# A change to a kernel

A Trainium2 kernel in Tile. Each change is traced through the code before it is run; then its result is given, and at the end why.

## The inputs

From the reference program:

~~~python
D_MODEL = 1024
BATCH = 1
SEQ = 2048
DEPTH = 1
HEAD_DIM = 64
MIX_WIDTH = D_MODEL
N_MIXERS = 4
HEADS_PER_MIXER = MIX_WIDTH // (N_MIXERS * HEAD_DIM)
GROUP_WIDTH = HEADS_PER_MIXER * HEAD_DIM
N_HEADS_TOTAL = N_MIXERS * HEADS_PER_MIXER
QUERY_BLOCK = 128
NUM_BUCKETS = 32
REL_MAX_DIST = 2048
DILATED_CONFIGS = ((128, 1), (512, 4), (2048, 16))
SWA_WINDOW = 128
SWA_KV_HEADS = HEADS_PER_MIXER // 2
DIFF_QK_DIM = HEAD_DIM // 2
CMP_LEN = 32
CMP_STRIDE = 16
CMP_HIDDEN = 256
SLC_BLOCK = 64
SLC_TOPK = 16
NSA_WINDOW = 512
NSA_BRANCHES = 3
RMS_EPS = 1e-6
NEG_INF = -1e30
FORCE_SELECT = 1e9
TINY = 1e-30
PROJ_SIZES = (
    GROUP_WIDTH, GROUP_WIDTH, GROUP_WIDTH,
    GROUP_WIDTH, SWA_KV_HEADS * HEAD_DIM, SWA_KV_HEADS * HEAD_DIM,
    GROUP_WIDTH, GROUP_WIDTH, GROUP_WIDTH,
    GROUP_WIDTH, HEAD_DIM, HEAD_DIM, HEAD_DIM, HEAD_DIM, HEAD_DIM, HEAD_DIM,
    HEADS_PER_MIXER * NSA_BRANCHES,
    MIX_WIDTH,
)
PROJ_WIDTH = sum(PROJ_SIZES)
def setup_inputs(seed: int = 0) -> dict:
    key = jax.random.key(seed)
    ks = jax.random.split(key, 15)
    nrm = lambda k, shape, sc: sc * jax.random.normal(k, shape, jnp.float32)
    return {
        'x': nrm(ks[0], (BATCH, SEQ, D_MODEL), 1.0),
        'rel_bias_table': nrm(ks[1], (NUM_BUCKETS, N_HEADS_TOTAL), 0.5),
        'norm_w': 1.0 + nrm(ks[2], (DEPTH, D_MODEL), 0.02),
        'w_in': nrm(ks[3], (DEPTH, D_MODEL, PROJ_WIDTH), D_MODEL ** -0.5),
        'w_out': nrm(ks[4], (DEPTH, MIX_WIDTH, D_MODEL), MIX_WIDTH ** -0.5),
        'qk_gain': 1.0 + nrm(ks[5], (DEPTH, 8, HEAD_DIM), 0.02),
        'qk_gain_diff': 1.0 + nrm(ks[6], (DEPTH, 2, DIFF_QK_DIM), 0.02),
        'attn_sinks': nrm(ks[7], (DEPTH, HEADS_PER_MIXER), 1.0),
        'diff_lambda': nrm(ks[8], (DEPTH, 4, DIFF_QK_DIM), 0.1),
        'diff_subln': 1.0 + nrm(ks[9], (DEPTH, HEAD_DIM), 0.02),
        'cmp_pos': nrm(ks[10], (DEPTH, 2, CMP_LEN, HEAD_DIM), 0.02),
        'cmp_w1': nrm(ks[11], (DEPTH, 2, CMP_LEN * HEAD_DIM, CMP_HIDDEN), (CMP_LEN * HEAD_DIM) ** -0.5),
        'cmp_b1': nrm(ks[12], (DEPTH, 2, CMP_HIDDEN), 0.02),
        'cmp_w2': nrm(ks[13], (DEPTH, 2, CMP_HIDDEN, HEAD_DIM), CMP_HIDDEN ** -0.5),
        'cmp_b2': nrm(ks[14], (DEPTH, 2, HEAD_DIM), 0.02),
    }
def setup_inputs(seed=0):
    import zlib
    import numpy as np
    out = dict(_drawn_inputs(seed))
    spreads = {}
    factors = {'norm_w': 5.385,
     'qk_gain': 8.0,
     'qk_gain_diff': 8.0,
     'attn_sinks': 8.0,
     'diff_lambda': 4.771,
     'diff_subln': 8.0,
     'cmp_pos': 8.0,
     'cmp_b1': 8.0,
     'cmp_b2': 8.0}
    for name, (base, spread) in spreads.items():
        noise = np.random.default_rng([zlib.crc32(name.encode()), seed]).standard_normal(out[name].shape)
        drawn = base * np.exp(spread * noise) if base else spread * noise
        out[name] = __import__('jax').numpy.asarray(drawn.astype(out[name].dtype))
    for name, factor in factors.items():
        out[name] = (out[name] * factor).astype(out[name].dtype)
    return out
~~~

## The kernel

This version passes the check below. Parts that the changes do not touch are left out, as marked.

~~~python
import math
from contextlib import ExitStack
import numpy as np
import concourse.bass as bass
import concourse.tile as tile
from concourse import mybir
from concourse._compat import with_exitstack
from concourse.masks import make_identity
F32 = mybir.dt.float32
F32R = mybir.dt.float32r
BF16 = mybir.dt.bfloat16
AF = mybir.ActivationFunctionType
OP = mybir.AluOpType
AX = mybir.AxisListType
S = 2048
D = 1024
# ... lines 17 to 19 left out
NEG = -1e30
BIG = 1e9
LOW = -3.0e38
# ... lines 23 to 78 left out
    add = np.where(forced, BIG, np.where(j > cur, NEG, 0.0)).astype(np.float32)
    sel = np.ascontiguousarray(add.reshape(NT, 128, 32)[8:].transpose(1, 0, 2))
    return _onehot(), blk, sel
def rev(t, hi, n):
    stop = hi - n
    return t[:, hi:(stop if stop >= 0 else None):-1]
@with_exitstack
def tile_hybrid_heads(ctx, tc, a):
    nc = tc.nc
    PE, V, A, G = nc.tensor, nc.vector, nc.scalar, nc.gpsimd
    sy = nc.sync
    ctx.enter_context(tc.manual_schedule())
    const = ctx.enter_context(tc.tile_pool(name="const", bufs=1))
    dram = ctx.enter_context(tc.tile_pool(name="dram", bufs=1, space=bass.MemoryType.DRAM))
# ... lines 93 to 101 left out
        def add(self, ready, f, split=False):
# ... lines 103 to 108 left out
    INF = 1e18
# ... lines 110 to 117 left out
    def op(eng, ns, after=0.0):
        T[eng] = max(T[eng], after) + ns
        return T[eng] + 120.0
# ... lines 121 to 126 left out
    def mv(dst, src, after=0.0):
        sy.dma_start(dst, src)
        T["SP"] = max(T["SP"], T["PE"], after) + 475.0
        run = 4.0 * min(dst.shape[-1], src.shape[-1])
        T["DMA"] = max(T["DMA"], T["SP"] + 650.0) + 4.0 * math.prod(dst.shape) / run * (4.7 + 0.0456 * run) / 16
        return T["DMA"] + 1900.0
# ... lines 133 to 146 left out
    def defer(ready, f):
        h = Later(ready, f)
        waiting.append(h)
        return h
    def urg():
        return max(urgent[0][0], at("pt"), free("th", 2) if urgent[0][2] else 0.0)
    def soon():
        return min([h.ready for h in waiting if h.f is not None] + [urg() for u in urgent[:1]] + [INF])
# ... lines 155 to 187 left out
    def free(tag, bufs):
        r = released.setdefault(tag, [])
        return r[len(r) - bufs] if len(r) >= bufs else 0.0
    def alloc(tag, bufs):
        r = released.setdefault(tag, [])
        while free(tag, bufs) == INF:
            force()
        t = free(tag, bufs)
        r.append(INF)
        return tag, len(r) - 1, t
    def release(h, t):
        released[h[0]][h[1]] = t
# ... lines 200 to 239 left out
    def drain(everything=False):
        poll()
        while everything and (waiting or urgent) or any(h.f is not None and not h.filler for h in waiting) or not all(u[3] for u in urgent):
            until = soon()
            while T["PE"] < until and fill_need() <= T["PE"]:
# ... lines 245 to 247 left out
    def drive(units, nbuf=3, depth=2, eager=lambda left: False):
# ... lines 249 to 258 left out
        while len(us) < len(units) or steps or tq or pq or cq:
            poll()
            while not steps and len(us) < len(units) and (
# ... lines 262 to 267 left out
            if pq and (not cq or pq[0][1] < len(us[pq[0][0]]["banks"]) - 1):
                k, bi = pq[0]
                r = max(us[k]["pready"].get(bi, INF), us[k].get("values", float)())
# ... lines 271 to 279 left out
            if fn < INF:
# ... lines 281 to 284 left out
            else:
                c = min(cand) if cand else (INF, 9)
# ... lines 287 to 293 left out
            elif c[1] == 1:
# ... lines 295 to 297 left out
                if bi == len(u["banks"]) - 1:
                    u.get("after", lambda: None)()
# ... lines 300 to 315 left out
    def turn_bank(u, bi):
        tr, rows, _ = u["banks"][bi]
        slot = take("pt")
        ps = ps_t.tile([128, 512], F32, name="pt")
        for x, src in enumerate(tr):
            PE.transpose(ps[:rows, x * 128:(x + 1) * 128], src(), ident)
# ... lines 322 to 325 left out
        u["split"][bi] = (ph, pl)
        A.activation(ph[:rows, :n], ps[:rows, :n], AF.Copy)
        e = op("ACT", av(n), e)
        def low():
            V.tensor_tensor(pl[:rows, :n], ps[:rows, :n], ph[:rows, :n], op=OP.subtract)
            e2 = op("DVE", vv(n), e)
            give(slot, e2)
            u["pready"][bi] = e2
        defer(e, low)
    def prods(u, bi):
        ph, pl = u["split"].pop(bi)
        _, rows, pr = u["banks"][bi]
# ... lines 338 to 343 left out
        for lhsT, c0, wd in pr:
            for x in (ph, pl):
                u["k"] += 1
                PE.matmul(u["po"][:, c0:c0 + wd], lhsT=lhsT(), rhs=x[:rows, col:col + wd],
# ... lines 348 to 350 left out
    def unit(pool, s1, banks, n, ready, close):
        return dict(pool=pool, s1=s1, banks=banks, n=n, ready=ready, close=close, split={}, pready={})
    def o_turn(ot, n, dst, wt=None):
        slot = take("pt")
        ps = ps_t.tile([128, 512], F32, name="pt")
# ... lines 356 to 367 left out
        give(slot, e)
        if wt is not None:
            G.tensor_tensor(dst, dst, wt.unsqueeze(2).broadcast_to([128, n, 64]), op=OP.mult)
            e = op("POOL", 147.0 + 1.67 * n * 64, e)
        return e
    def bc_row(src, n):
        return bass.AP(tensor=src.tensor, offset=src.offset, ap=[[0, 128], [1, n]])
# ... lines 375 to 381 stand in the diff
    re = const.tile([128, NT], F32, name="re")
    gains = const.tile([128, 9], F32, name="gains")
# ... lines 384 to 389 stand in the diff
    GROUPS = {"C": [0, 0, 4, 4], "A": [1, 1, 5, 5], "B": [2, 2, 6], "D": [3, 3, 7, None]}
    fvec = dram.tile([16, LB], F32, name="fvec")
    TQ = {g: dram.tile([256, 2, S], F32, name="tq" + g) for g in "CDAB"}
    TK = {g: dram.tile([KROWS[g], 2, S], F32, name="tk" + g) for g in "CDAB"}
    TC = [dram.tile([128, 16, 128], F32, name="tc%d" % i) for i in range(2)]
    VV = {g: dram.tile([S, VAT[g][1] * 128], F32, name="vv" + g) for g in "CDAB"}
    dg_d = dram.tile([S, 12], F32, name="dg_d")
    blk_d = dram.tile([32, S], F32, name="blk_d")
    gate_d = dram.tile([S, D], F32, name="gate_d")
# ... lines 399 to 405 left out
    def raw(t):
# ... lines 407 to 409 left out
        return mv(dst, bass.AP(tensor=v.tensor, offset=v.offset, ap=[[1, 128], [1, width]]))
    def constant_loads(bp):
        mv(gains, a["gains"])
        mv(post, a["cmp_pos"])
        mv(subln, bc_row(a["diff_subln"], 64))
        mv(sink, bc_row(a["attn_sinks"], 4))
        dl = bp.tile([128, 196], F32, name="dl")
        mv(dl[:, :128], bc_row(a["diff_lambda"], 128))
# ... lines 418 to 424 stand in the diff
        V.tensor_tensor(lp, dl4[:, :, 0, :], dl4[:, :, 1, :], op=OP.mult)
# ... lines 426 to 438 stand in the diff
                V.tensor_copy(tp[r, :], tb[r, :])
                if k < i:
                    V.tensor_tensor(tb[r, :], tb[r, :], tp[r, :], op=OP.subtract)
        e = 0.0
        oh = bp.tile([128, LB], BF16, name="oh")
        yield mv(oh, a["onehot"])
        for b0 in range(0, LB, 2048):
            m = min(2048, LB - b0)
            fs = bp.tile([16, 2048], F32, name="fs", bufs=2)
            for c0 in range(0, m, 512):
# ... lines 449 to 452 left out
                PE.matmul(ps[0:16, :n], lhsT=tp, rhs=oh[:, b0 + c0:b0 + c0 + n], start=True, stop=True)
# ... lines 454 to 458 left out
    wb = const.tile([128, 16 * WMAX], F32R, name="wb")
    px = ctx.enter_context(tc.tile_pool(name="px", bufs=2))
    progress = {}
    GORDER = "CDAB"
# ... lines 463 to 483 left out
    def split_soon(n, c):
        xt_ready[n, c] = INF
# ... lines 486 to 491 left out
    def weights(g, first=None):
# ... lines 493 to 495 left out
        for hf in range(2):
            for k in range(KT):
                wready[g, hf, k] = INF
        def load(i, after=0.0):
            hf, k = divmod(i, KT)
            lo, hi = CH[hf]
            if first:
                rw = first.tile([128, 512], F32, name="raw0", bufs=16)
            else:
                rw = px.tile([128, 512], F32, name="raw", bufs=4)
            e = mv(rw[:, :hi - lo], a["w_" + g][k][:, lo:hi], after)
            if (hf, k) in locked:
                parked[hf, k] = (e, lambda: split(i, rw, e))
            else:
                defer(e, lambda: split(i, rw, e))
        def split(i, rw, e):
            hf, k = divmod(i, KT)
            lo, hi = CH[hf]
            h, l = W[k]
            A.activation(h[:, lo:hi], rw[:, :hi - lo], AF.Copy, scale=nw[:, k:k + 1])
            e = op("ACT", av(hi - lo, 1), e)
            def low():
                V.scalar_tensor_tensor(l[:, lo:hi], rw[:, :hi - lo], nw[:, k:k + 1], h[:, lo:hi],
                                       op0=OP.mult, op1=OP.subtract)
                wready[g, hf, k] = op("DVE", vv(hi - lo) + 62.0, e)
                if i + depth < 2 * KT:
                    load(i + depth, wready[g, hf, k])
            defer(e, low)
        return load
    def project(g, first=None):
# ... lines 526 to 533 left out
        after = GORDER[GORDER.index(g) + 1:][:1]
        def row_scale(t):
            xr = first.tile([128, D], F32, name="xr", bufs=2)
            r = mv(xr, a["x"][t * 128:(t + 1) * 128, :])
            def go():
                sq = first.tile([128, D], F32, name="sqx", bufs=1)
                ss = px.tile([128, 2], F32, name="ssx")
                A.activation(sq, xr, AF.Square, accum_out=ss[:, 0:1])
# ... lines 542 to 544 left out
                G.tensor_tensor(rr[:, t:t + 1], ss[:, 0:1], expo[:, 0:1], op=OP.pow)
                op("POOL", 900.0, e)
            return defer(r, go)
        def evac_qk(t, ps, e, st, keep):
# ... lines 549 to 551 left out
            hs = alloc("sq", 1)
# ... lines 553 to 555 left out
            if g == "D":
                A.activation(st[:, nn:512], st[:, nn:512], AF.Copy, scale=rr[:, t:t + 1])
                op("ACT", av(128, 1))
            ss = px.tile([128, 16], F32, name="ss")
            def two():
# ... lines 561 to 563 left out
                e2 = op("DVE", vv(nn), e)
                release(hs, e2)
                V.tensor_scalar(ss[:, :nh], ss[:, :nh], 1.0 / dh, re[:, t:t + 1], op0=OP.mult, op1=OP.add)
                e2 = op("DVE", 130.0)
                G.tensor_tensor(ss[:, :nh], ss[:, :nh], expo[:, :nh], op=OP.pow)
                e3 = op("POOL", 190.0 * nh + 100.0, e2)
# ... lines 570 to 583 left out
        def values(t, ps, lo, e, then):
            rows = slice(t * 128, (t + 1) * 128)
            r1 = rr[:, t:t + 1]
            vp = ps[:, va - lo:ve - lo].rearrange("p (h d) -> p h d", d=64)
            hd = alloc("vst", 2)
# ... lines 589 to 591 left out
            def low():
                V.scalar_tensor_tensor(vs[:, :nv, 64:128], vp, r1, vs[:, :nv, 0:64], op0=OP.mult, op1=OP.subtract)
                e2 = op("DVE", vv(nv * 64) + 62.0, e)
# ... lines 595 to 600 left out
        def gates(t, ps, e):
            rows = slice(t * 128, (t + 1) * 128)
            e0 = max(ve, 512)
            hd = alloc("gst", 2)
            gt = px.tile([128, 420], F32, name="gst")
# ... lines 606 to 615 left out
        def turn(t3, j, gi, keep):
# ... lines 617 to 625 left out
            dst, r0 = TQ[g] if j < 2 else TK[g], j % 2 * 128
            def split(src, gc, e):
                hd = alloc("th", 2)
                th = px.tile([128, 512], F32R, name="th")
                tl = px.tile([128, 512], F32R, name="tl")
                A.activation(th, src, AF.Copy, scale=gc)
                e = op("ACT", av(512, 1), max(e, hd[2]))
                def low():
                    V.scalar_tensor_tensor(tl, src, gc, th, op0=OP.mult, op1=OP.subtract)
                    e2 = op("DVE", vv(512) + 62.0, e)
                    def go():
                        mv(dst[r0:r0 + 128, 0, s4], raw(th))
                        release(hd, mv(dst[r0:r0 + 128, 1, s4], raw(tl)))
                        stored_one("T", g, t3 // 4)
                    defer(e2, go)
                    give(slot, e2)
                defer(e, low)
# ... lines 643 to 645 left out
            def version(v, e):
                hd = alloc("sq", 1)
# ... lines 648 to 653 left out
                def go():
                    p = t3 // 4
                    e2 = mv(TC[v][:, :, p * 32:(p + 1) * 32], xs.rearrange("p (l c) -> p l c", l=16))
# ... lines 657 to 775 left out
    def give_row(h, t):
        rows, i, n = h
# ... lines 778 to 783 left out
    def row_steps(pool, store, qk, H, t, need, done):
        nk = (t + 1) * 128
        st = {}
        steps = []
        def chunk(ci, k0, n):
            if ci == 0:
                st["row"], st["h"] = store.take(nk)
                st["mx"] = pool.tile([128, 4], F32, name="mx", bufs=8)
# ... lines 792 to 801 left out
            if k0 + n == nk:
                nm = pool.tile([128, 1], F32, name="nm", bufs=8)
                V.tensor_reduce(nm, st["mx"][:, :ci + 1], AX.X, OP.max, negate=True)
# ... lines 805 to 823 left out
    def group_c():
      with tc.tile_pool(name="cs", bufs=1) as cs, tc.tile_pool(name="cw", bufs=2) as cw:
        H = cs.tile([128, S], F32, name="H")
# ... lines 827 to 854 left out
        def make(h, t0):
            rows, part, held = {}, {}, {}
            rt = {}
            den = cw.tile([128, 2, 2], F32, name="den", bufs=6)
# ... lines 859 to 914 left out
            def close(ot):
                O = cw.tile([128, 2, 64], F32, name="O")
# ... lines 917 to 921 left out
                def rest():
                    for i in range(2):
                        A.activation(sq, O[:, i], AF.Square, accum_out=ss[:, i:i + 1])
                    e2 = op("ACT", 2 * av(64, 1), e)
# ... lines 926 to 944 left out
    def compress(cm):
# ... lines 946 to 951 left out
        for ti in range(2):
# ... lines 953 to 966 left out
            def load(c):
                rw = cm.tile([128, 512], F32, name="raw", bufs=2)
# ... lines 969 to 976 left out
            for c in range(8):
                rw, e = raws[c]
# ... lines 979 to 1023 left out
        A.activation(sq, kc, AF.Square, accum_out=ss)
# ... lines 1025 to 1032 left out
        st = {}
# ... lines 1034 to 1050 left out
    def group_d():
      with tc.tile_pool(name="dk", bufs=1) as dk:
# ... lines 1053 to 1093 left out
        with tc.tile_pool(name="dq", bufs=1) as dq, tc.tile_pool(name="dw", bufs=2) as dw:
# ... lines 1095 to 1110 left out
            def win_unit(t):
# ... lines 1112 to 1115 left out
                def scores(h, c):
                    if h == 0 and c == 0:
# ... lines 1118 to 1120 left out
                        st["mx"] = dw.tile([128, 4, 2], F32, name="mxw")
                        st["nm"] = dw.tile([128, 4], F32, name="nmw")
                        st["den"] = dw.tile([128, 4], F32, name="denw", bufs=4)
                    if c == 0:
                        st[h] = dw.tile([128, 640], F32, name="pw%d" % h)
                    P = st[h]
# ... lines 1127 to 1137 left out
                    if c == nch - 1:
                        nm = st["nm"][:, h:h + 1]
                        V.tensor_reduce(nm, st["mx"][:, h, :nch], AX.X, OP.max, negate=True)
# ... lines 1141 to 1160 left out
        with tc.tile_pool(name="ds", bufs=1) as ds_:
          selT = ds_.tile([96, 8, 128], BF16, name="selT")
          VS = ds_.tile([128, 16, 128], F32R, name="VSs")
          H = ds_.tile([128, S], F32, name="Hs")
# ... lines 1165 to 1177 left out
          with tc.tile_pool(name="dc", bufs=2) as dw:
# ... lines 1179 to 1193 left out
            def cmp_unit(t):
                n = 32 * ((8 * t + 8 + 31) // 32)
                st = {}
                def scores():
# ... lines 1198 to 1205 left out
                    P = dw.tile([128, 4, 128], F32, name="pc4", bufs=6)
                    mx = dw.tile([128, 4], F32, name="mxc", bufs=8)
                    den = dw.tile([128, 4], F32, name="denc", bufs=8)
# ... lines 1209 to 1224 left out
                    def weights():
                        for h in range(4):
                            A.activation(P[:, h, :n], P[:, h, :n], AF.Exp, bias=mx[:, h:h + 1],
                                         accum_out=den[:, h:h + 1])
# ... lines 1229 to 1231 left out
                    V.tensor_scalar(st["den"], st["den"], 1e-30, None, op0=OP.max)
# ... lines 1233 to 1239 left out
            def choose(t, P, den, n, selc):
# ... lines 1241 to 1243 left out
                V.reciprocal(rd, den)
                e = op("DVE", 100.0)
                for h in range(4):
                    A.activation(pn[:, h, 1:n + 1], P[:, h, :n], AF.Copy, scale=rd[:, h:h + 1])
                e = op("ACT", 4 * av(n, 1), e)
                picked.append(defer(e, lambda: largest(t, n, selc, e)))
            def largest(t, n, selc, e):
# ... lines 1251 to 1262 left out
                V.tensor_scalar(ng, im, -1.5e30, NEG, op0=OP.is_gt, op1=OP.mult)
                e = op("DVE", 3200.0, e)
                def turn_ng():
# ... lines 1266 to 1268 left out
                    e2 = op("PE", 107.0) + 60.0
                    V.tensor_copy(selT[64:96, t - 8, :], pt[0:32, 0:128])
                    give(slot, op("DVE", vv(128), e2))
# ... lines 1272 to 1276 left out
          with tc.tile_pool(name="dx", bufs=2) as dx:
            start("A", before_a(), more)
            PR = Rows([dx.tile([128, S], F32, name="prow%d" % i, bufs=1) for i in range(4)])
            def make(h, t0):
                rows, rt, held = {}, {}, []
                den = dx.tile([128, 2], F32, name="dens", bufs=6)
                def setup():
                    if t0 == 0 and h:
                        tm["l"] = tm["h"] = INF
                        def pieces():
                            tm["l"] = hankel(H[:, 0:512], 12 + h, "full", 512)
                            tm["h"] = hankel(H[:, 512:S], 12 + h, "full", S - 512, 512)
# ... lines 1289 to 1293 left out
                def done(i):
                    def f(row, hr, nm, nk, e):
                        held.append(hr)
                        A.activation(row[:, :nk], row[:, :nk], AF.Exp, bias=nm, accum_out=den[:, i:i + 1])
                        rt[i] = op("ACT", av(nk, 2), e)
                        rows[i] = row
                    return f
                def need():
                    return max(tm["h" if t0 >= 4 else "l"], sready.get((h, t0 // 4 * 4), INF))
                s1 = [(lambda: 0.0, setup)]
                for i in range(2):
                    t = t0 + i
                    qs = [lambda x=x, t=t: Qc[h, t0 // 4 * 4][x][:, (t % 4) * 128:(t % 4 + 1) * 128] for x in range(2)]
                    s1 += row_steps(dx, PR, [(qs[0], KK[0][:, 0]), (qs[1], KK[0][0:96, 1])], H, t, need, done(i))
                def close(ot):
                    ts = slice(t0, t0 + 2)
                    O = dx.tile([128, 2, 64], F32, name="Os", bufs=4)
                    yp = dx.tile([128, 2, 64], F32, name="yps", bufs=4)
                    mv(yp, dv(yp_d)[:, ts, h * 64:h * 64 + 64])
                    V.reciprocal(den, den)
                    V.tensor_tensor(den, den, sg4[:, ts, h, 1], op=OP.mult)
                    op("DVE", 250.0)
                    e = o_turn(ot, 2, O, den)
                    G.tensor_tensor(O, O, yp, op=OP.add)
                    e = op("POOL", 420.0, e)
                    def store():
                        mv(dv(y_d["D"])[:, ts, h * 64:h * 64 + 64], O)
                        dstored[t0] = dstored.get(t0, 0) + 1
                    closing(defer(e + (LATE if (h, t0) != (3, 14) else 0.0), store))
                u = unit(dx, s1, causal_banks(rows, t0, lambda b: VS[:, b, :]), 2,
# ... lines 1324 to 1333 left out
    def qk_load(h, x):
# ... lines 1335 to 1338 left out
        else:
            c = slice((x - 2) // 2 * n, ((x - 2) // 2 + 1) * n)
            aready[h] = mv(raw(k)[x % 2::2, :, c], TK["A"][h * 64:h * 64 + 64, :, c])
    ORDER = [(h, r, q0) for h in range(4) for r in (16, 4) for q0 in range(0, 16, 4)]
    def v_load(n):
        h, r, q0 = ORDER[n]
        hd = alloc("AV", 4)
        t_ = px.tile([128, 4, 128], F32R, name="th" if hd[1] % 2 else "tl")
# ... lines 1347 to 1349 left out
        vready[h, r, q0] = mv(raw(t_), src, hd[2])
        Vs[h, r, q0] = (t_, hd)
        vnext[0] = n + 1
    vnext = [0]
    def v_more():
        while vnext[0] < len(ORDER) and free("AV", 4) < INF:
            v_load(vnext[0])
    def before_a():
        yield lambda: 0.0 if have_all("B") and not any(f[0] == "B" for f in fillers) else INF
# ... lines 1359 to 1363 left out
    def group_ab():
      with tc.tile_pool(name="aw", bufs=2) as aw, tc.tile_pool(name="as", bufs=1) as as_:
        QK.append((as_.tile([128, S], F32R, name="AQ"), KK[0]))
        Hs[ORDER[0][:2]] = KK[1]
        def h_load(h, r):
            H = as_.tile([128, 256], F32, name="AH", bufs=2)
            hankel(H[:, :128 if r == 16 else 256], h, "a%d" % r, 128 if r == 16 else 256)
            Hs[h, r] = H
        def a_unit(r, q0, setup, room, need, source, stats, close):
            nb = 16 // r
            st = {}
            prevs = [1 if (q0 + j) % nb > 0 else 0 for j in range(4)]
            def scores(half):
# ... lines 1377 to 1384 stand in the diff
                    n = 128 * (1 + prevs[j])
                    s0 = (j % 2) * 256
                    for x in range(2):
                        PE.matmul(ps[:, s0:s0 + n], lhsT=qs(j), rhs=ks(x, j, prevs[j]), start=(x == 0), stop=(x == 1))
                        e = op("PE", mm(n) if r == 1 else max(217.0, 0.92 * n)) + 60.0
# ... lines 1390 to 1406 stand in the diff
            jobs = []
            for j in range(4):
                nxt_ = j < 3 and prevs[j + 1]
                jobs.append((j, [(j, prevs[j])] + ([(j + 1, 0)] if nxt_ else [])))
            if prevs[0]:
                jobs.insert(3, (-1, [(0, 0)]))
            packs, cur, used = [], [], 0
# ... lines 1414 to 1421 left out
            for pk in packs:
                tr = [(lambda j=j, b=b: st["P"][:, j, b * 128:(b + 1) * 128]) for vb, cc in pk for j, b in cc]
                banks.append((tr, 128, [((lambda vb=vb: u["v"](vb)), cc[0][0] * 128, 128 * len(cc)) for vb, cc in pk]))
            u = unit(as_, [(room, setup), (need, lambda: scores(0)), (need, lambda: scores(1))], banks, 4,
                     lambda bi: st["e"] if st.get("half") == 2 else None, close)
            return u
        def make_a(n):
# ... lines 1429 to 1432 left out
            def tiles(O):
                return O[:, q0:q0 + 4] if nb == 1 else O[:, q0 // nb::r]
            def setup():
                if h < 3 and 1 <= n % 8 <= 6:
                    qk_load(h + 1, n % 8 - 1)
                if q0 == 0:
                    res[h, r][1] = alloc("AO", 4)
                    res[h, r][0] = aw.tile([128, 16, 66], F32, name="AO", bufs=4)
                if 4 < n < len(ORDER) - 3 and q0 == 4:
                    h_load(*ORDER[n + 3][:2])
                if n == 16:
                    for j in range(4):
                        BH[j] = as_.tile([128, 256], F32, name="BH%d" % j)
                        hankel(BH[j], 4 + j, "b", 256)
                if n == len(ORDER) - 5:
                    for j in range(4):
                        hankel(raw(A1H(j)), j, "a1", 256)
# ... lines 1450 to 1452 left out
            def source():
                Q, K = QK[h % 2]
                def cols(j, i0, n):
                    rho, i = divmod(q0 + j, nb)
                    c0 = rho + r * 128 * (i - i0)
                    return slice(c0, c0 + (n - 1) * r + 1, r)
                return (lambda j: Q[:, cols(j, 0, 128)]), (lambda x, j, p: K[:, x, cols(j, p, 128 * (1 + p))]), Hs[h, r]
            def after():
                release(Vs[h, r, q0][1], T["PE"])
                defer(T["PE"] + 1500.0, v_more)
            def close(ot):
                O, hd = res[h, r][:2]
                e = o_turn(ot, 4, tiles(O)[:, :, 0:64])
# ... lines 1466 to 1469 left out
                def again():
                    e = mv(*reversed(order(o16_d[h], O)))
                    res[h, 16].append(e)
                def back():
                    e = mv(o16_d[h].rearrange("(p r) c -> p r c", r=16), O)
                    defer(e, again)
                def merge():
# ... lines 1477 to 1479 left out
                    V.tensor_tensor(mn, O[:, :, 65], O16[:, :, 65], op=OP.min)
                    V.tensor_tensor(mg[:, 0], mn, O[:, :, 65], op=OP.subtract)
                    V.tensor_tensor(mg[:, 1], mn, O16[:, :, 65], op=OP.subtract)
                    e1 = op("DVE", 250.0, max(e, e16))
                    def one():
                        A.activation(mg, mg, AF.Exp)
                        e2 = op("ACT", av(32), e1)
                        for i, o in enumerate((O, O16)):
                            G.tensor_tensor(o[:, :, 0:65], o[:, :, 0:65],
                                            mg[:, i].unsqueeze(2).broadcast_to([128, 16, 65]), op=OP.mult)
                        G.tensor_tensor(O[:, :, 0:65], O[:, :, 0:65], O16[:, :, 0:65], op=OP.add)
                        G.tensor_copy(O[:, :, 65], mn)
                        e3 = op("POOL", 3 * 1900.0 + 180.0, e2)
                        release(h16, e3)
                        def go():
                            release(hd, mv(*order(oc_d[h], O)))
# ... lines 1496 to 1506 left out
            def room():
                if not have_all("A"):
                    return INF
                return 0.0 if q0 else free("AO", 4)
            u = a_unit(r, q0, setup, room, lambda: max(at("s"), aready[h]), source,
                       lambda: tiles(res[h, r][0]), close)
            u["after"] = after
            u["values"] = lambda: vready.get((h, r, q0), INF)
# ... lines 1515 to 1521 left out
        def a_load(m):
            q0, h = AORDER[m]
            hd, hr = alloc("A1", 2), alloc("AO", 4)
# ... lines 1525 to 1532 left out
            a1ready[m] = mv(raw(Va[:, :n]), dv(VV["A"])[:, lo:q0 + 4, h * 128:(h + 1) * 128])
            AO = aw.tile([128, 16, 66], F32, name="AO", bufs=4)
            R = AO[:, 0:8].rearrange("p (i t) c -> p i t c", i=2)
# ... lines 1536 to 1540 left out
            As[m] = (Q, K, Va, R, hd, hr, e, lo, Y)
        def a_more():
            while (len(As) < len(AORDER) and AORDER[len(As)][1] in merged and free("A1", 2) < INF
                   and free("AO", 4) < INF):
                a_load(len(As))
        def make_a1(m):
            q0, h = AORDER[m]
            def source():
                Q, K, lo = As[m][0], As[m][1], As[m][7]
                return ((lambda j: Q[:, j * 128:(j + 1) * 128]),
                        (lambda x, j, p: K[:, x, (q0 + j - p - lo) * 128:(q0 + j + 1 - lo) * 128]), raw(A1H(h)))
            def close(ot):
                R = As[m][3]
                e = o_turn(ot, 4, R[:, 0, :, 0:64])
                while pend:
                    pend.pop(0).run()
                pend.append(defer(max(e, As[m][6]), lambda: join(m, q0, h, max(e, As[m][6]))))
            def after():
                release(As[m][4], T["PE"])
# ... lines 1560 to 1567 left out
            u = a_unit(1, q0, setup, lambda: 0.0, lambda: max(at("s"), a1ready.get(m, INF)), source,
                       lambda: As[m][3][:, 0], close)
            u["after"] = after
# ... lines 1571 to 1573 left out
        def join(m, q0, h, e):
            R, Y = As[m][3], As[m][8]
            low, den = R[:, :, :, 65], R[:, :, :, 64]
            ms = as_.tile([128, 2, 4], F32, name="amm", bufs=3)
            mn = as_.tile([128, 4], F32, name="amn", bufs=3)
            dd = as_.tile([128, 2, 4], F32, name="add", bufs=3)
# ... lines 1580 to 1582 left out
            def one():
                A.activation(ms, ms, AF.Exp)
                e1 = op("ACT", av(8) + 20.0, e)
                G.tensor_tensor(dd, ms, den, op=OP.mult)
                e1 = op("POOL", 150.0, e1)
                defer(e1, lambda: two(e1))
            def two(e1):
# ... lines 1590 to 1592 left out
                e2 = op("DVE", 450.0, e1)
# ... lines 1594 to 1596 left out
                half = slice(h % 2 * 64, h % 2 * 64 + 64)
                G.tensor_tensor(Y[:, :, half], R[:, 0, :, 0:64], R[:, 1, :, 0:64], op=OP.add)
                e3 = op("POOL", 2 * 580.0 + 690.0, e2)
                def go():
                    e = mv(dv(y_d["A"])[:, q0:q0 + 4, h * 64 - 64:h * 64 + 64], Y)
                    release(As[m - 1][5], e)
                    release(As[m][5], e)
# ... lines 1604 to 1607 left out
            while pend2:
# ... lines 1609 to 1611 left out
        BH = {}
        BORDER = [(g, t0) for t0 in range(0, 16, 2) for g in range(2)]
        def b_load(g, t0):
            hd = alloc("BK", 2)
# ... lines 1616 to 1620 left out
            T["SP"] = max(T["SP"], hd[2])
            load_q(Qb, "B", 2 * g, 2, t0 * 128, 256)
            load_k(Kb[:, :, :n], "B", g * 64, lo * 128, n)
            bready[g, t0] = mv(raw(Vb)[:, :n // 128], dv(VV["B"])[:, lo:t0 + 2, g * 128:(g + 1) * 128])
            Bs[g, t0] = (Kb, Vb, Qb, lo, hd)
        def b_more():
            while len(Bs) < len(BORDER) and free("BK", 2) < INF:
                b_load(*BORDER[len(Bs)])
        blast = []
        def make_b(n):
            g, t0 = BORDER[n]
            st = {}
            def scores(i):
# ... lines 1634 to 1642 stand in the diff
                slot = take("s")
                ps = ps_s.tile([128, 512], F32, name="s")
                for j in range(2):
                    s0 = j * 256
                    for x, kk in enumerate((Kb[:, 0], Kb[:, 1])):
                        PE.matmul(ps[:, s0:s0 + n], lhsT=Qb[:, j, i * 128:(i + 1) * 128],
                                  rhs=kk[:, (t - pv - lo) * 128:(t + 1 - lo) * 128], start=(x == 0), stop=(x == 1))
# ... lines 1650 to 1668 stand in the diff
            for i in range(2):
                pv = 1 if t0 + i > 0 else 0
                tr = [(lambda i=i, j=j, b=b: st["P"][:, i, j, b * 128:(b + 1) * 128])
                      for b in range(1 + pv) for j in range(2)]
                banks.append((tr, 128, [((lambda i=i, b=b, pv=pv: Bs[g, t0][1][:, t0 + i - pv + b - Bs[g, t0][3], :]),
                                         i * 256, 256) for b in range(1 + pv)]))
            def close(ot):
                O = px.tile([128, 420], F32, name="gst")[:, 0:256].rearrange("p (j d) -> p j d", j=4)
                nm, den = st["nm"], st["den"]
                es = as_.tile([128, 4], F32, name="bes", bufs=2)
                V.tensor_tensor(es.rearrange("p (i j) -> p i j", j=2), nm.rearrange("p (i j) -> p i j", j=2),
                                sink[:, 2 * g:2 * g + 2].unsqueeze(1).broadcast_to([128, 2, 2]), op=OP.add)
                e = op("DVE", 72.0)
                A.activation(es, es, AF.Exp)
                e = op("ACT", 200.0, e)
                V.tensor_tensor(den, den, es, op=OP.add)
                V.reciprocal(den, den)
                op("DVE", 300.0, e)
                e = o_turn(ot, 4, O, den)
                def store():
                    mv(dv(y_d["B"])[:, t0:t0 + 2, g * 128:g * 128 + 128], O.rearrange("p (t j) d -> p t (j d)", j=2))
                    stored[t0] = stored.get(t0, 0) + 1
                while blast:
                    blast.pop(0).run()
                blast.append(defer(e + LATE2, store))
            need = lambda: max(at("s"), bready.get((g, t0), INF))
            u = unit(as_, [(need, lambda: scores(0)), (need, lambda: scores(1))], banks, 4,
                     lambda bi: st.get(bi), close)
            def after():
                release(Bs[g, t0][4], T["PE"])
                defer(T["PE"] + 1500.0, b_more)
            u["after"] = after
# ... lines 1701 to 1706 left out
    OCH = [(k, c) for c in range(2) for k in range(4)]
    OW, oready = {}, {(half, c): INF for half in ("CD", "AB") for c in OCH}
    ROW0 = {"CD": 512, "AB": 0}
    olocked, oparked = set(), {}
    def out_unlock(k):
        for i in [i for i in olocked if 1024 * (i + 1) <= 2 * WMAX * (k + 1)]:
            olocked.discard(i)
            if i in oparked:
                r, f = oparked.pop(i)
                defer(max(r, T["PE"] + 120.0), f)
    def out_first():
        olocked.update(range(8))
        out_weights("CD", [(wb[:, 1024 * i:1024 * i + 512], wb[:, 1024 * i + 512:1024 * i + 1024]) for i in range(8)])
# ... lines 1720 to 1733 stand in the diff
            OW[half, OCH[i]] = (h, l)
# ... lines 1735 to 1740 stand in the diff
        for i in range(OAHEAD):
            load(i)
    def out_proj():
        JOBS = ([(t, ("CD",), a["x"], acc_d) for t in range(OSPLIT)] + [(t, ("AB",), acc_d, a["out"]) for t in range(OSPLIT)]
                + [(t, ("CD", "AB"), a["x"], a["out"]) for t in range(OSPLIT, NT)])
        PARTS = [(t, half) for t, halves, _, _ in JOBS for half in halves]
        Z, R, zready = {}, {}, {}
        at_ = {"load": 0, "part": 0}
        def there(t, half):
            if half == "CD":
                return dstored.get(t // 2 * 2, 0) == 4
# ... lines 1752 to 1758 stand in the diff
            t, half = PARTS[n]
            rows = slice(t * 128, (t + 1) * 128)
# ... lines 1761 to 1776 stand in the diff
            e = op("ACT", av(512), max(e, hd[2]))
# ... lines 1778 to 1783 stand in the diff
                urgent.add(e3, lambda: turn(n, yt), False)
            defer(e, rest)
        def turn(n, yt):
            slot = take("pt")
            ps = ps_t.tile([128, 512], F32, name="pt")
            for i in range(4):
                PE.transpose(ps[:, i * 128:(i + 1) * 128], yt[:, i * 128:(i + 1) * 128], ident)
# ... lines 1791 to 1796 left out
            zready[n] = INF
            def low():
                V.tensor_tensor(yl, ps, yh, op=OP.subtract)
                zready[n] = op("DVE", vv(512), e)
                give(slot, zready[n])
            defer(e, low)
        yield lambda: 0.0 if count.get(("gates",), 0) == 64 else INF
# ... lines 1804 to 1806 left out
        for n, (t, halves, _, dst) in enumerate(JOBS):
            at_["part"] = p0
            prepare()
            for c in range(2):
                ps = None
                for x, half in enumerate(halves):
                    for k in range(4):
                        def need():
                            prepare()
                            return max(zready.get(p0 + x, INF), at("j") if ps is None else 0.0, oready[half, (k, c)])
# ... lines 1817 to 1821 left out
                        ks = slice(k * 128, (k + 1) * 128)
                        for i, (xx, ww) in enumerate(((yh, 0), (yh, 1), (yl, 0))):
                            PE.matmul(ps, lhsT=xx[:, ks], rhs=OW[half, (k, c)][ww], start=(x == 0 and k == 0 and i == 0),
# ... lines 1825 to 1832 left out
                def go(xr=xr, hk=hk, t=t, c=c, dst=dst):
                    release(hk, mv(dst[t * 128:(t + 1) * 128, c * 512:(c + 1) * 512], xr))
                defer(e, go)
            p0 += len(halves)
    with tc.tile_pool(name="first", bufs=1) as fp:
# ... lines 1838 to 1851 left out
def host_arrays(inputs):
# ... lines 1853 to 1859 left out
    two = lambda i, j: np.concatenate([g[:, i], g[:, j]])[:, None]
    gains = np.concatenate([gd[:, 0:1], two(0, 0), two(2, 2), two(4, 4),
                            gd[:, 1:2], two(1, 1), two(3, 3), two(6, 7), np.repeat(g[:, 5], 2)[:, None]], 1)
    arrs = {
# ... lines 1864 to 1866 left out
        "w_out": f("w_out")[0],
        "rel_bias_table": f("rel_bias_table"),
        "gains": gains,
# ... lines 1870 to 1897 left out
~~~

## The check

Each version is built for the chip and then run in the instruction-level simulator with its race detector on. The run must end, and the outputs must be finite and agree with the reference within bounds. A version can fail by a data race, a semaphore race, a deadlock, NaN or inf, wrong values, a read of memory that it has not written, or a refusal by the build. The simulator fills memory that was never written with NaN and refuses most reads of bytes that still belong to an earlier tile. Tile gives a tile its slot at its first write; tiles of one tag take their slots in the order in which the code first writes them, while other ready work may be reordered; a deadlock over slots is found when the kernel is built.

## Change 1, to the kernel above

~~~diff
--- before.py
+++ after.py
@@ -375,7 +375,7 @@
     ident = const.tile([128, 128], F32, name="ident")
     make_identity(nc, ident)
     nw = const.tile([128, KT], F32, name="nw")
-    expo = const.tile([128, 32], F32, name="expo")
+    expo = const.tile([128, 16], F32, name="expo")
     V.memset(expo, -0.5)
     A.activation(expo[:, 0:1], expo[:, 0:1], AF.Copy)
     rr = const.tile([128, NT], F32, name="rr")
@@ -384,6 +384,7 @@
     post = const.tile([128, 32], F32, name="post")
     subln = const.tile([128, 64], F32, name="subln")
     sink = const.tile([128, 4], F32, name="sink")
+    nsink = const.tile([128, 4], F32, name="nsink")
     nlam = const.tile([128, 1], F32, name="nlam")
     gcol = lambda i: gains[:, i:i + 1]
     KROWS = {"C": 256, "A": 256, "B": 128, "D": 128}
@@ -418,7 +419,8 @@
         return dl
     def small_constants(dl):
         V.tensor_scalar(gains[:, 0:1], gains[:, 0:1], 32.0 ** -0.5, None, op0=OP.mult)
-        V.tensor_scalar(gains[:, 1:4], gains[:, 1:4], 0.125, None, op0=OP.mult)
+        V.tensor_scalar(gains[:, 1:3], gains[:, 1:3], -0.125, None, op0=OP.mult)
+        V.tensor_scalar(gains[:, 3:4], gains[:, 3:4], 0.125, None, op0=OP.mult)
         V.tensor_scalar(subln, subln, 0.8, None, op0=OP.mult)
         dl4 = dl[:, :128].rearrange("p (a b c) -> p a b c", a=2, b=2)
         lp = dl[:, 128:192].rearrange("p (a c) -> p a c", a=2)
@@ -426,13 +428,16 @@
         ls = dl[:, 192:196]
         V.tensor_reduce(ls[:, 0:2], lp, AX.X, OP.add)
         A.activation(ls[:, 2:4], ls[:, 0:2], AF.Exp)
+        V.tensor_scalar(nsink, sink, -1.0, None, op0=OP.mult)
         V.scalar_tensor_tensor(nlam, ls[:, 3:4], -0.2, ls[:, 2:3], op0=OP.add, op1=OP.subtract)
     def bias_vectors(bp):
         tb = bp.tile([97, 16], F32, name="tb")
         for i in range(3):
             mv(tb[i * 32:(i + 1) * 32, :], a["rel_bias_table"])
         tp = bp.tile([128, 16], BF16, name="tp")
-        V.memset(tp[96:128, :], NEG)
+        V.memset(tp[96:128, 0:8], -NEG)
+        V.memset(tp[96:128, 8:16], NEG)
+        V.tensor_scalar(tb[:, 0:8], tb[:, 0:8], -1.0, None, op0=OP.mult)
         for i in range(3):
             r = slice(i * 32, (i + 1) * 32)
             for k in range(i + 1):
@@ -1377,8 +1382,7 @@
                 qs, ks, H = source()
                 if half == 0:
                     st["P"] = aw.tile([128, 4, 256], F32, name="ap", bufs=3)
-                    st["mx"] = aw.tile([128, 4], F32, name="amx", bufs=4)
-                P, mx, O = st["P"], st["mx"], stats()
+                P, O = st["P"], stats()
                 slot = take("s")
                 ps = ps_s.tile([128, 512], F32, name="s")
                 for j in (2 * half, 2 * half + 1):
@@ -1390,17 +1394,15 @@
                 for j in (2 * half, 2 * half + 1):
                     n = 128 * (1 + prevs[j])
                     s0 = (j % 2) * 256
-                    V.tensor_tensor_reduce(P[:, j, :n], ps[:, s0:s0 + n], rev(H, n - 1, n), 1.0, LOW,
-                                           OP.add, OP.max, mx[:, j:j + 1])
+                    V.tensor_tensor_reduce(P[:, j, :n], ps[:, s0:s0 + n], rev(H, n - 1, n), 1.0, -LOW,
+                                           OP.add, OP.min, O[:, j, 65:66])
                     e = op("DVE", vv(n), e)
                 give(slot, e)
-                two = slice(2 * half, 2 * half + 2)
-                V.tensor_scalar(O[:, two, 65], mx[:, two], -1.0, None, op0=OP.mult)
-                e = op("DVE", 72.0, e)
                 def weights():
                     for j in (2 * half, 2 * half + 1):
                         n = 128 * (1 + prevs[j])
-                        A.activation(P[:, j, :n], P[:, j, :n], AF.Exp, bias=O[:, j, 65:66], accum_out=O[:, j, 64:65])
+                        A.activation(P[:, j, :n], P[:, j, :n], AF.Exp, bias=O[:, j, 65:66], scale=-1.0,
+                                     accum_out=O[:, j, 64:65])
                         st["e"] = op("ACT", av(n, 2), e)
                     st["half"] = st.get("half", 0) + 1
                 defer(e, weights)
@@ -1634,9 +1636,9 @@
                 Kb, Vb, Qb, lo, _ = Bs[g, t0]
                 if i == 0:
                     st["P"] = aw.tile([128, 4, 256], F32, name="ap", bufs=3).rearrange("p (i j) c -> p i j c", i=2)
-                    for x in ("mx", "nm", "den"):
+                    for x in ("nm", "den"):
                         st[x] = as_.tile([128, 4], F32, name="b" + x, bufs=5)
-                P, mx, nm, den = st["P"], st["mx"], st["nm"], st["den"]
+                P, nm, den = st["P"], st["nm"], st["den"]
                 t = t0 + i
                 pv = 1 if t > 0 else 0
                 n = 128 * (1 + pv)
@@ -1650,19 +1652,18 @@
                         e = op("PE", mm(n)) + 60.0
                 for j in range(2):
                     s0 = j * 256
-                    V.tensor_tensor_reduce(P[:, i, j, :n], ps[:, s0:s0 + n], rev(BH[2 * g + j], n - 1, n), 1.0, LOW,
-                                           OP.add, OP.max, mx[:, i * 2 + j:i * 2 + j + 1])
+                    V.tensor_tensor_reduce(P[:, i, j, :n], ps[:, s0:s0 + n], rev(BH[2 * g + j], n - 1, n), 1.0, -LOW,
+                                           OP.add, OP.min, nm[:, i * 2 + j:i * 2 + j + 1])
                     e = op("DVE", vv(n), e)
                 give(slot, e)
                 c = slice(i * 2, i * 2 + 2)
-                V.tensor_tensor(nm[:, c], mx[:, c], sink[:, 2 * g:2 * g + 2], op=OP.max)
-                V.tensor_scalar(nm[:, c], nm[:, c], -1.0, None, op0=OP.mult)
-                e = op("DVE", 260.0, e)
+                V.tensor_tensor(nm[:, c], nm[:, c], nsink[:, 2 * g:2 * g + 2], op=OP.min)
+                e = op("DVE", 130.0, e)
                 def weights():
                     for j in range(2):
                         x = i * 2 + j
                         A.activation(P[:, i, j, :n], P[:, i, j, :n], AF.Exp, bias=nm[:, x:x + 1],
-                                     accum_out=den[:, x:x + 1])
+                                     scale=-1.0, accum_out=den[:, x:x + 1])
                         st[i] = op("ACT", av(n, 2), e)
                 defer(e, weights)
             banks = []
@@ -1720,14 +1721,15 @@
     def out_weights(half, places):
         def load(i, after=0.0):
             k, c = OCH[i]
+            hd = alloc("raw", 4)
             rw = px.tile([128, 512], F32, name="raw", bufs=4)
             r0 = ROW0[half] + k * 128
-            e = mv(rw, a["w_out"][r0:r0 + 128, c * 512:(c + 1) * 512], after)
+            e = mv(rw, a["w_out"][r0:r0 + 128, c * 512:(c + 1) * 512], max(after, hd[2]))
             if half == "CD" and i in olocked:
-                oparked[i] = (e, lambda: split(i, rw, e))
+                oparked[i] = (e, lambda: split(i, rw, e, hd))
             else:
-                defer(e, lambda: split(i, rw, e))
-        def split(i, rw, e):
+                defer(e, lambda: split(i, rw, e, hd))
+        def split(i, rw, e, hd):
             h, l = places[i]
             A.activation(h, rw, AF.Copy, scale=0.5)
             e = op("ACT", av(512, 1), e)
@@ -1735,6 +1737,7 @@
             def low():
                 V.scalar_tensor_tensor(l, rw, 0.5, h, op0=OP.mult, op1=OP.subtract)
                 oready[half, OCH[i]] = op("DVE", vv(512) + 62.0, e)
+                release(hd, oready[half, OCH[i]])
                 if i + OAHEAD < 8:
                     load(i + OAHEAD, oready[half, OCH[i]])
             defer(e, low)
@@ -1752,7 +1755,7 @@
             return astored.get(t // 4 * 4, 0) == 4 and stored.get(t // 2 * 2, 0) == 2
         def prepare():
             n = at_["load"]
-            while n < min(len(PARTS), at_["part"] + 3) and (n < 2 or n - 2 in zready) and there(*PARTS[n]):
+            while n < min(len(PARTS), at_["part"] + 3) and (n < 2 or n - 2 in zready) and there(*PARTS[n]) and free("raw", 4) < INF:
                 load(n)
                 n = at_["load"] = n + 1
         def load(n):
@@ -1761,16 +1764,17 @@
             yt = px.tile([128, 512], F32, name="xt")
             for i, g in enumerate(half):
                 mv(yt[:, i * 256:(i + 1) * 256], y_d[g][rows, :])
+            hg = alloc("raw", 4)
             gt = px.tile([128, 512], F32, name="raw", bufs=4)
-            e = mv(gt, gate_d[rows, ROW0[half]:ROW0[half] + 512])
-            defer(e, lambda: gate(n, yt, gt, e))
+            e = mv(gt, gate_d[rows, ROW0[half]:ROW0[half] + 512], hg[2])
+            defer(e, lambda: gate(n, yt, gt, e, hg))
         def r_load(n):
             t, _, src, _ = JOBS[n]
             for c in range(2):
                 hk = alloc("stqk", 5)
                 R[n, c] = (px.tile([128, 512], F32, name="stqk", bufs=5), hk)
                 mv(R[n, c][0], src[t * 128:(t + 1) * 128, c * 512:(c + 1) * 512])
-        def gate(n, yt, gt, e):
+        def gate(n, yt, gt, e, hg):
             hd = alloc("sq", 1)
             th = px.tile([128, 512], F32, name="sq", bufs=1)
             A.activation(th, gt, AF.Tanh, scale=0.5)
@@ -1778,6 +1782,7 @@
             def rest():
                 V.scalar_tensor_tensor(th, th, 1.0, gt, op0=OP.add, op1=OP.mult)
                 e2 = op("DVE", vv(512), e)
+                release(hg, e2)
                 G.tensor_tensor(yt, yt, th, op=OP.mult)
                 e3 = op("POOL", 1250.0, e2)
                 release(hd, e3)
~~~

### Trace

1. The hunks, in order.
- `expo` narrows from 32 to 16 columns (const pool).
- `nsink` [128, 4] F32 is new (const, 16 bytes per partition).
- `gains[:, 1:3]` is scaled by -0.125; `gains[:, 3:4]` keeps 0.125.
- `nsink` is written from `sink` in `small_constants`.
- `tp[96:128, 0:8]` gets `-NEG` and `8:16` gets `NEG`; `tb[:, 0:8]` is negated in place on VectorE.
- `a_unit` drops `amx`; the reduction uses `OP.min`, starts at `-LOW` and accumulates into `O[:, j, 65:66]`; the Exp takes `scale=-1.0`.
- `make_b` drops `bmx`; min accumulates into `nm`, then a min with `nsink`; the Exp takes `scale=-1.0`.
- `out_weights`, `prepare`, `load`, `gate` and `rest` gain an `alloc("raw", 4)` and a `release` around the px tag `raw`.

2. Can any printed read of `expo` pass column 16? The printed reads are `expo[:, 0:1]` and `expo[:, :nh]`. The latter pairs with `ss[:, :nh]`, where `ss = px.tile([128, 16], ...)`, so nh is at most 16. Group C has the smallest head size, 32: 8 query and 8 key heads of 32 make nh = 16, which fits exactly. Reads in left-out lines cannot be judged.

3. Which groups use the negated gains? `GROUPS` gives A columns 1, 1, B columns 2, 2, D columns 3, 3 and C column 0. The slice `1:3` is columns 1 and 2, so only the queries of A and B change sign. The key columns 5 and 6 do not move. The scores of A and B become -q·k, and those of C and D stay.

4. Which bias columns belong to A and B? A calls `hankel(H[...], h, ...)` with h in 0..3, plus `hankel(raw(A1H(j)), j, "a1", 256)`. B calls `hankel(BH[j], 4 + j, "b", 256)`, columns 4..7. D uses `12 + h`. Columns 0:8 are therefore exactly A and B. The mask row for these is `-NEG` = +1e30, and 1e30 lies in bf16's range. The split `tb - tp` is linear, so negation before it is sound for rows that hold the table.

5. Which rows of `tb` does the new instruction read? The tile is `tb = bp.tile([97, 16], F32, name="tb")`, which is 97 partitions, 0 to 96. The writes are `mv(tb[i * 32:(i + 1) * 32, :], a["rel_bias_table"])` for i = 0, 1, 2:
- i = 0: partitions 0..31.
- i = 1: partitions 32..63.
- i = 2: partitions 64..95.

The hunk runs unbroken from the tile call to the new line. Between them stand only these loads, the `tp` tile and the two memsets on `tp`, so partition 96 has no writer. `V.tensor_scalar(tb[:, 0:8], tb[:, 0:8], -1.0, ...)` takes all 97 partitions, because `tb[:, ...]` does not cut dim 0.

6. Did the old code read partition 96 of `tb`? Its printed reads use `r = slice(i * 32, (i + 1) * 32)`, last trip 64..95: `V.tensor_copy(tp[r, :], tb[r, :])` and the subtraction on `tb[r, :]`. Row 96 was allocated but never touched there. The change is thus the first to read it, 8 floats at partition 96. Row 96 of the matmul operand comes from `tp[96:128]`, a different tile, so the result would not carry into `fvec`. The source bytes are nevertheless either NaN fill or an earlier tile's bytes, and the check refuses such a read even though its result is unused.

7. Could a wait or slot order rescue that read? The three DMA loads are true producers for partitions 0..95 and the VectorE instruction can wait on them. No instruction produces partition 96, so no order makes it written. The fault holds on every schedule.

8. The memsets on `tp` start at partition 96 with 32 partitions, and their column halves 0:8 and 8:16 cover the 16 columns. Nothing is missing there.

9. Algebra of `a_unit`. P = -(s), accumulator = min(-s) = -max(s), started at +3.0e38. Exp of `-1.0 * P + O[:, j, 65:66]` is exp(s - max s). A masked P near +1e30 gives exp(-1e30) = 0. The Trainium skill's ScalarE page gives `func(scale * in + bias)`, so the negative scale acts before the bias. For half = 0, j = 0, 1 write `O[:, 0, 65:66]` and `O[:, 1, 65:66]`; for half = 1, j = 2, 3. With r = 4, q0 = 8, `O[:, 2::4]` has four entries, so j stays in range. The column still holds -max, as `merge` expects with its `OP.min`.

10. Is the accumulator read safely by ScalarE? The skill's VectorE page warns that a same-engine read of a fresh [P,1] result needs a semaphore; here the reader is on another engine, and Tile tracks the tile dependency. In B the reader of `nm[:, c]` is the next VectorE instruction, `V.tensor_tensor(nm[:, c], nm[:, c], nsink...)`, a tracked read-after-write on the same tile, so Tile generates its wait.

11. B values: nm = min(-max s, -sink) = -max(max s, sink). `close` adds `sink` and takes Exp, giving exp(sink - m). `nsink` is written in `small_constants` from `sink`, which `constant_loads` fills by `mv(sink, ...)`. Name and writer agree.

12. The `raw` handles. In `load`, four outstanding handles make `alloc` call `force()`. A normal handle is released in `low` before `load(i + OAHEAD)` allocates, so the count does not grow there. The gate handle is released in `rest` after `gt`'s last reader, `V.scalar_tensor_tensor(th, th, 1.0, gt, ...)`. `prepare` enters only with `free("raw", 4) < INF`, so its `alloc` does not force. Could parked CD loads keep all four? `OAHEAD`, `force` and the AB call are left out, so this stays open as a risk without a shown failure.

13. Weighing. The sign changes are consistent through gain, bias, mask, reduction, Exp and sink. The raw accounting has an open but unproven risk. The certain fault is step 5: the negation of `tb[:, 0:8]` reads partition 96, which no load fills. It runs in the bias setup, before any attention unit. The forecast is a refused read of unwritten memory; the nearest alternative is the same read reported as NaN on the way.

Verdict before the run: it reads memory that it has not written, or goes out of bounds (chance of passing: 12 in 100).

### Result

The version read memory that it had not written, or went out of bounds.

~~~text
RuntimeError: Attempt to read data for sbuf tensor tb_302 (id: 61) accessed memory that's partially uninitialized
~~~

## Trying a fix

Step 5 already found this fault: `tb_302` in the message is the tile `tb` of 97 partitions, and its uninitialized part is partition 96, columns 0:8, which the negation on `tb[:, 0:8]` reads. The repair limits that operand to partitions 0 to 95, which the three loads write.

~~~diff
--- before.py
+++ after.py
@@ -438,5 +438,5 @@
         V.memset(tp[96:128, 0:8], -NEG)
         V.memset(tp[96:128, 8:16], NEG)
-        V.tensor_scalar(tb[:, 0:8], tb[:, 0:8], -1.0, None, op0=OP.mult)
+        V.tensor_scalar(tb[0:96, 0:8], tb[0:96, 0:8], -1.0, None, op0=OP.mult)
         for i in range(3):
             r = slice(i * 32, (i + 1) * 32)
~~~

The negation now reads 96 partitions, all filled by the three loads, and the later splits read only those rows. The mask rows come from the memsets on `tp`, so no sign is lost. No tile or space is added. Remaining risk lies in what the first stop hid: the `raw` handles, whose other users are partly left out, and the accumulator column of `O` in the A units. The sign algebra holds, so a pass is likelier than not. Chance of passing: 77 in 100.

The patched version passed the check.

The run confirms that the bounded negation, with the rest of the change kept, passes the check; the patched version was not run on a chip. The patch cures the fault, since the read of the unfilled row is gone. It adds no order and gives up neither an overlap nor a part of the change. The printed lines show no other whole-tile read of `tb` to mend.

## Why change 1 failed

The deciding rule is that an operand that a VectorE instruction reads may name only bytes that some instruction has written before the read, whether or not the result is used. It comes from the check. Before the change, the printed reads of `tb` all went through `tb[r, :]`, which stops at the last loaded row.

Only the checker objects. The Trainium skill's VectorE page makes each partition lane independent, the stray result would stay in its own row of `tb`, and the matmul takes its mask rows from `tp`. The failing version was not run on a chip.

The trace in hindsight. The forecast before the change was right. Step 5 decided it by counting allocated against loaded partitions, and step 7 showed that no order helps. Step 4's claim that columns 0:8 are exactly A and B rests partly on a left-out line, since the columns of C are not printed. Step 12 left the `raw` handles open because `OAHEAD`, `force` and the AB call are not shown. The patched version keeps that accounting, the sign changes and `nsink`, and it passed, so those doubts did not show as a fault in the simulator.

To carry over. When a change adds or widens a read of a tile, compare the bytes that the operand names with the bytes written before it. A slice that does not cut dim 0 takes every allocated partition, loaded or not.
